# A change to a kernel

A Trainium2 kernel in raw Bass. Each change is traced through the code before it is run; then its result is given, and at the end why.

## The inputs

From the reference program:

~~~python
D_MODEL = 1024
BATCH = 1
SEQ = 256
DEPTH = 2
D_FF = 2816
RET_HEADS = 4
RET_QK_DIM = 128
RET_V_DIM = 128
RET_CHUNK = 128
MLA_HEADS = 8
MLA_NOPE = 64
MLA_ROPE = 32
MLA_V = 64
Q_LORA = 256
KV_LORA = 128
Q_BLOCK = 128
ROPE_THETA = 10000.0
EPS = 1e-6
RET_Q_W = RET_HEADS * RET_QK_DIM
RET_V_W = RET_HEADS * RET_V_DIM
IN_SPLITS = [RET_Q_W, RET_Q_W, RET_V_W, RET_V_W, Q_LORA, KV_LORA, MLA_ROPE]
IN_WIDTH = sum(IN_SPLITS)
IN_OFFSETS = list(np.cumsum(IN_SPLITS)[:-1])
MIX_WIDTH = RET_HEADS * RET_V_DIM + MLA_HEADS * MLA_V
DEPTH_2 = 1
GRID_W = 64
ATTN_HEADS = 8
ATTN_KV_HEADS = 2
GQA_GROUP = ATTN_HEADS // ATTN_KV_HEADS
HEAD_DIM = 64
ROPE_AXIS_DIM = HEAD_DIM // 2
HGRN_HEADS = 4
HGRN_DK = 128
HGRN_DV = 128
HGRN_CHUNK = 32
HGRN_SCALE = HGRN_DK ** -0.5
N_GROUPS = 4
EXPERTS_PER_GROUP = 8
N_EXPERTS = N_GROUPS * EXPERTS_PER_GROUP
TOP_K = 2
D_EXPERT = 512
ATTN_Q_W = ATTN_HEADS * HEAD_DIM
ATTN_KV_W = ATTN_KV_HEADS * HEAD_DIM
HGRN_K_W = HGRN_HEADS * HGRN_DK
def setup_inputs(seed=0):
    out = dict(first_inputs(seed))
    for name, value in second_inputs(seed + 1).items():
        if name != "x":
            out[name + "_2"] = value
    return out
def setup_inputs(seed=0):
    import zlib
    import numpy as np
    out = dict(_drawn_inputs(seed))
    spreads = {}
    factors = {'ret_head_norm': 3.318,
     'q_lat_norm': 7.483,
     'kv_lat_norm': 6.282,
     'qn_nope': 5.081,
     'qn_rope': 8.0,
     'kn_nope': 8.0,
     'kn_rope': 8.0,
     'g_mix_2': 3.902,
     'q_norm_2': 8.0,
     'k_norm_2': 8.0,
     'hgrn_norm_2': 18.97,
     'lb_fwd_2': 3.49,
     'lb_bwd_2': 3.903,
     'b_router_group_2': 30.456,
     'b_router_expert_2': 64.0,
     'g_ffn_2': 8.0,
     'w_router_group_2': 3.465,
     'w_router_expert_2': 3.402,
     'w_exp_gate_2': 3.228,
     'w_exp_up_2': 3.019,
     'w_exp_down_2': 3.013}
    for name, (base, spread) in spreads.items():
        noise = np.random.default_rng([zlib.crc32(name.encode()), seed]).standard_normal(out[name].shape)
        drawn = base * np.exp(spread * noise) if base else spread * noise
        out[name] = __import__('jax').numpy.asarray(drawn.astype(out[name].dtype))
    for name, factor in factors.items():
        out[name] = (out[name] * factor).astype(out[name].dtype)
    return out
~~~

## The kernel

This version passes the check below. Parts that the changes do not touch are left out, as marked.

~~~python
import math
from contextlib import ExitStack
import numpy as np
import concourse.bass as bass
from concourse import mybir
ACT = mybir.ActivationFunctionType
ALU = mybir.AluOpType
F32 = mybir.dt.float32
F32R = mybir.dt.float32r
I32 = mybir.dt.int32
AX = mybir.AxisListType.X
P = 128
D = 1024
S = 256
T = S // P
KC = D // P
# ... lines 17 to 21 left out
HALF = 1024
# ... lines 23 to 25 left out
RH, RD = 4, 128
# ... lines 27 to 31 left out
AH, AKV, AD = 8, 2, 64
GH, GD, GC = 4, 128, 32
# ... lines 34 to 36 left out
NG, EG, NE, FE = 4, 8, 32, 512
BS = 32
Q = P // BS
MAXB = 2 * S // BS + NE
FK = FE // P
LOGITS = NG + NE
RING = 3
def constants():
    lg = np.log(1.0 - 2.0 ** (-5.0 - np.arange(RH, dtype=np.float64)))
    m, c = np.arange(P)[:, None, None], np.arange(S)[None, None, :]
    rel = (c - m).astype(np.float64)
# ... lines 48 to 56 left out
    same = np.arange(P)[:, None] // GC == np.arange(P)[None, :] // GC
    later = np.arange(P)[None, :] >= np.arange(P)[:, None]
    reach = np.stack([same & later, same & later.T], axis=1).astype(np.int32)
    carry = np.broadcast_to((np.arange(HALF) % GC != 0).astype(np.float32), (P, HALF))
    p, k = np.arange(P)[:, None], np.arange(MAXB + 1)[None, :]
    slots = p % BS + BS * k
    ids = np.arange(NE)[None, :]
# ... lines 64 to 71 stand in the diff
TWO_PI = (6.28125, 1.9350051879882812e-3, 3.019916050561733e-7)
PI_BELOW = 3.1415925
def program(nc, a, out, stages):
    with ExitStack() as ctx:
        def sb(name, shape, dt=F32):
            return ctx.enter_context(nc.sbuf_tensor(name, shape, dt))
        def sem(name):
            return ctx.enter_context(nc.semaphore(name))
        base = (nc.sbuf_base + 31) // 32 * 32
        KB = 1024
        def at(name, shape, kb, dt=F32):
            return nc.alloc_sbuf_tensor_at(name, shape, dt, offset=base + int(kb * KB))
# ... lines 84 to 87 left out
        xn = at("xn", [P, T, D], 104)
        hhi = at("hhi", [P, KC, S], 112, F32R)
        hlo = at("hlo", [P, KC, S], 120, F32R)
        gain = at("gain", [P, D], 128)
# ... lines 92 to 153 left out
        gate = [at(f"gate{c}", [P, T, 512], 132 + 4 * c) for c in range(4)]
# ... lines 155 to 162 left out
        sin_m = at("sin_m", [P, T, ROPE // 2], 199.125)
        g_ret = at("g_ret", [P, RH * RD], 199.25)
        g_lat = at("g_lat", [P, LAT], 201.25)
# ... lines 166 to 172 stand in the diff
        both = at("both", [P, T, NE], 122)
        place = at("place", [P, T, 2, NE], 122.25)
        e8 = at("e8", [P, T, NE], 122.75)
        g4 = at("g4", [P, T, 6, NG], 123)
        x8 = at("x8", [P, T, 6, EG], 123.25)
        blocks = at("blocks", [P, 3, NE], 123.75)
        over = at("over", [P, NE, S // BS - 1], 125)
# ... lines 180 to 202 stand in the diff
        freq = at("freq", [P, NF], 144)
        sums = at("sums", [P, 2, MH, T], 205.25)
        bank = [ctx.enter_context(nc.psum_tensor(f"bank{i}", [P, 512], F32)) for i in range(8)]
        Y = bank[0:4]
        GU = bank[4:6]
# ... lines 208 to 217 left out
        xn_ready = sem("xn_ready")
# ... lines 219 to 226 left out
        y_ready = sem("y_ready")
# ... lines 228 to 312 left out
        route_loaded = sem("route_loaded")
# ... lines 314 to 321 left out
        rows_done = sem("rows_done")
        rows_ready = sem("rows_ready")
# ... lines 324 to 339 stand in the diff
        give_step = sem("give_step")
        give_ready = sem("give_ready")
        given = sem("given")
        OPEN = 1
        plan = []
        b0, m0 = 0, SLOTS - 1
        moe = stages[-1][0] == "moe"
# ... lines 347 to 428 left out
        def _(sp):
            sp.dma_start(x[:], a["x"][0].rearrange("(t p) d -> p t d", p=P)).then_inc(x_loaded, 16)
            sp.dma_start(ident[:], a["ident"]).then_inc(x_loaded, 16)
            def load_constants():
                sp.dma_start(pos_i[:], a["positions"]).then_inc(consts_loaded, 16)
                sp.dma_start(freq[:], a["freq"]).then_inc(consts_loaded, 16)
                sp.dma_start(decay[:], a["decay"]).then_inc(consts_loaded, 16)
                sp.dma_start(causal[:], a["causal"]).then_inc(consts_loaded, 16)
            def ffn_batch(i, par, cols, wait):
                _, l, n = plan[i][0]
                wg, wu, wd = (a[f"ffn{n}_w_{w}"] for w in ("gate", "up", "down"))
                for j in range(3):
                    if wait is not None:
                        sp.wait_ge(lo_ready, wait[j])
                    if j < 2:
                        src = (wg, wu)[j][l, :, bass.ds(cols * 2 * P, 2 * P)].rearrange("(k p) f -> p k f", p=P)
                        dst = raw[:, par, j, :].rearrange("p (k f) -> p k f", f=2 * P)
                    else:
                        src = wd[l, bass.ds(cols * 2 * P, 2 * P), :].rearrange("(h p) n -> p h n", p=P)
                        dst = raw[:, par, j, :].rearrange("p (h n) -> p h n", n=D)
                    sp.dma_start(dst, src).then_inc(raw_landed[par][j], 16)
            def mid_batch(i, k, wait):
                par = (plan[i][1] + k) % 2
                for j in range(3):
                    if wait is not None:
                        sp.wait_ge(lo_ready, wait[j])
                    src, n = (mid_jobs(plan[i][0][1]) if plan[i][0][0] == "mid" else mix2_jobs())[3 * k + j]
                    dst = raw[:, par, j, 0:2 * n]
                    if len(src.shape) == 3:
                        dst = dst.rearrange("p (k n) -> p k n", n=src.shape[2])
                    sp.dma_start(dst, src).then_inc(raw_landed[par][j], 16)
            for i, (st, b, m) in enumerate(plan):
                before = [None if i == 0 else last_use(i - 1, batches(i - 1) - 2 + k) for k in range(2)]
                if st[0] == "ffn":
# ... lines 463 to 467 left out
                    with sp.Fori(0, 4) as r:
                        for k in range(2):
                            ffn_batch(i, (b + 3 + k) % 2, r * 2 + (3 + k), [w + r * 12 for w in last_use(i, k + 1)])
                else:
                    for k in range(batches(i)):
                        mid_batch(i, k, before[k] if k < 2 else last_use(i, k - 2))
# ... lines 474 to 486 stand in the diff
                    for k in range(2):
                        for w in last_use(last, batches(last) - 2 + k):
                            sp.wait_ge(lo_ready, w)
                expert(0, 0, None)
                sp.wait_ge(tr_ready, 4 * columns_index(last) + 12)
                expert(2, 2, None)
                sp.wait_ge(x_ready, 4 * last + 4)
                expert(1, 1, None)
                sp.wait_ge(cum_ready, 1)
# ... lines 496 to 501 left out
            sp.wait_ge(x_ready, 4 * len(stages))
            sp.dma_start(out[0].rearrange("(t p) d -> p t d", p=P), x[:]).then_inc(stored, 16)
            sp.wait_ge(stored, 16)
        @block.gpsimd
        def _(gp):
            last_mid = None
            for i, (st, b, m) in enumerate(plan):
                name = {"ffn": f"ffn{st[-1]}_norm", "mid": "mix_norm", "mix2": "g_mix_2"}[st[0]]
                if i:
                    gp.wait_ge(xn_ready, 2 * i)
                gp.dma_start(gain[:], a[name][layer(st):layer(st) + 1, :].broadcast_to([P, D])).then_inc(gain_loaded, 16)
                if st[0] == "mix2":
                    gp.wait_ge(xn_ready, 2 * i + 2)
                    for dst, src in [(axial[:], a["axial"]), (lb_in[:], a["lb_cols"]),
                                     (g_hn[:], a["hgrn_norm_2"][0:1, :].broadcast_to([P, GD]))]:
                        gp.dma_start(dst, src).then_inc(m2_loaded, 16)
                    gp.wait_ge(tr_ready, 4 * columns_index(i) + 4)
                    for dst, src in [(carry[:], a["carry"]), (reach[:], a["reach"])]:
                        gp.dma_start(dst, src).then_inc(late_loaded, 16)
# ... lines 521 to 523 left out
                    for e, src in enumerate((a["q_norm_2"], a["k_norm_2"])):
                        gp.dma_start(g_64[:, e, :], src[0:1, :].broadcast_to([P, AD])).then_inc(late_loaded, 16)
                if st[0] == "mid":
# ... lines 527 to 535 left out
                    ]:
                        gp.dma_start(dst, src.broadcast_to([P, dst.shape[1]])).then_inc(mgain_loaded, 16)
            if moe:
                i = len(plan)
                gp.wait_ge(aqk_ready, 2)
# ... lines 541 to 548 stand in the diff
                ]:
                    gp.dma_start(dst, src).then_inc(route_loaded, 16)
        @block.scalar
        def _(act):
            def split_hi(st, par, value, job, half, m, slot, inc=1):
# ... lines 554 to 556 left out
                src = landed_view(par, st, job, half)
                nc.scalar.activation(slot_view(whi, slot, src), src, ACT.Copy).then_inc(hi_ready, inc)
            def columns(n):
                for g in range(4):
                    t, h = g // 2, g % 2
                    act.wait_ge(tr_ready, 4 * n + g + 1)
                    nc.scalar.activation(hhi[:, 4 * h:4 * h + 4, t * P:(t + 1) * P],
                                         TR[g][:].rearrange("p (k c) -> p k c", c=P),
                                         ACT.Copy).then_inc(hhi_ready, 1)
# ... lines 566 to 569 left out
            def ffn(i):
                st, b, m = plan[i]
                base = 22 * kind_index(i)
                def window(c, o, r, last=False):
# ... lines 574 to 576 left out
                    nc.scalar.activation(th[:, o % 2, :], GU[o % 2][:, 0:S], ACT.Tanh, scale=0.5).then_inc(th_ready, 1)
                    split_hi(st, (b + k) % 2, batch_value(b + k, r), 2, o % 2, m + 3 * c, m + 3 * o, 3 if tail else 1)
                    act.wait_ge(actf_ready, base + c + 1)
                    nc.scalar.activation(act_hi[:, o % 2, :], act_f[:, o % 2, :], ACT.Copy).then_inc(acthi_ready, 1)
# ... lines 581 to 603 left out
            def mixer(i):
# ... lines 605 to 609 left out
                for t in range(T):
                    nc.scalar.activation(b4[:, t, :], bank[t][:, 0:CB], ACT.Copy).then_inc(b4_ready, 1)
# ... lines 612 to 614 left out
                for t in range(T):
                    act.wait_ge(lattr_ready, 2 * z + t + 1)
                    nc.scalar.activation(lat_hi[:, :, t * P:(t + 1) * P],
                                         bank[6 + t][:, 0:LAT].rearrange("p (k c) -> p k c", c=P),
                                         ACT.Copy).then_inc(lathi_ready, 1)
# ... lines 620 to 671 left out
            def mixer2(i):
# ... lines 673 to 679 left out
                def factors(d):
# ... lines 681 to 686 left out
                    last = GC - 1 if d == 0 else 0
# ... lines 688 to 717 left out
                for t in range(T):
                    nc.scalar.activation(g_v[:, t, :], bank[4 + t][:], ACT.Copy).then_inc(v2_ready, 1)
                splits(21)
                product(9)
                for t in range(T):
                    nc.scalar.activation(aqkv[:, t, 0:512], bank[6 + t][:], ACT.Copy).then_inc(aq2_ready, 1)
# ... lines 724 to 727 left out
                for t in range(T):
                    nc.scalar.activation(aqkv[:, t, 512:768], bank[4 + t][:, 0:S], ACT.Copy).then_inc(aq2_ready, 1)
# ... lines 730 to 732 left out
                for t in range(T):
                    nc.scalar.activation(g_g[:, t, :], bank[6 + t][:], ACT.Tanh, scale=0.5).then_inc(hgth_ready, 1)
# ... lines 735 to 749 left out
                for g in range(6):
# ... lines 751 to 753 left out
                    dst = aT_q[0:AD, 4 * e:4 * e + 4, t * P:(t + 1) * P] if e < 2 else aT_k[0:AD, :, t * P:(t + 1) * P]
                    nc.scalar.activation(dst, bank[2 + g % 4][0:AD, 0:n * P].rearrange("p (h c) -> p h c", c=P),
                                         ACT.Copy).then_inc(aT_ready, 1)
# ... lines 757 to 780 left out
            def experts(i):
                n = columns_index(i)
                for g in range(4):
                    t, h = g // 2, g % 2
                    act.wait_ge(tr_ready, 4 * n + g + 1)
                    nc.scalar.activation(hcol[:, 4 * h:4 * h + 4, t * P:(t + 1) * P],
                                         TR[g][:].rearrange("p (k c) -> p k c", c=P), ACT.Copy).then_inc(hhi_ready, 1)
# ... lines 788 to 790 left out
                nc.scalar.activation(x8[:, :, 1, :], x8[:, :, 0, :], ACT.Exp).then_inc(eexp_ready, 1)
                act.wait_ge(rows_done, 1)
# ... lines 793 to 813 stand in the diff
                nc.scalar.activation(turns[:], ang[:], ACT.Sin, scale=0.5).then_inc(sines_ready, 1)
                for (s_, n0, n1) in ((sin_r, 0, RD // 2), (sin_m, RD // 2, NF)):
                    nc.scalar.activation(s_[:], ang[:, :, n0:n1], ACT.Sin).then_inc(sines_ready, 1)
                nc.scalar.preload_act_table(ACT.Tanh)
            nc.scalar.preload_act_table(ACT.Tanh)
            for i, (st, b, m) in enumerate(plan):
# ... lines 820 to 830 left out
        def _(dve):
            steps = [0]
            def link(*ins):
                for step in ins:
                    steps[0] += 1
                    step.then_inc(dve_step, 1)
                dve.wait_ge(dve_step, steps[0])
            def split_lo(st, par, job, half, m, slot, inc=1):
                dve.wait_ge(hi_ready, m + 1)
                src = landed_view(par, st, job, half)
                nc.vector.tensor_tensor(slot_view(wlo, slot, src), src,
                                        slot_view(whi, slot, src).bitcast(F32), ALU.subtract).then_inc(lo_ready, inc)
# ... lines 843 to 856 left out
            def columns(n):
                for g in range(4):
                    t, h = g // 2, g % 2
                    dve.wait_ge(hhi_ready, 4 * n + g + 1)
                    nc.vector.tensor_tensor(hlo[:, 4 * h:4 * h + 4, t * P:(t + 1) * P],
                                            TR[g][:].rearrange("p (k c) -> p k c", c=P),
                                            hhi[:, 4 * h:4 * h + 4, t * P:(t + 1) * P].bitcast(F32),
                                            ALU.subtract).then_inc(hlo_ready, 1)
            def update_x(i, scale):
                dve.wait_ge(y_ready, i + 1)
# ... lines 867 to 871 left out
            def ffn(i):
                st, b, m = plan[i]
                base = 22 * kind_index(i)
                def window(c, o, last=False):
# ... lines 876 to 885 left out
                    nc.vector.tensor_tensor(act_lo[:, o % 2, :], act_f[:, o % 2, :],
                                            act_hi[:, o % 2, :].bitcast(F32), ALU.subtract).then_inc(actlo_ready, 1)
# ... lines 888 to 913 left out
            def mixer(i):
# ... lines 915 to 917 left out
                def rope(t, o, src, ready):
                    c = cos_r[:, t:t + 1, :].broadcast_to([P, 2 * RH, RD // 2])
                    s_ = sin_r[:, t:t + 1, :].broadcast_to([P, 2 * RH, RD // 2])
                    xx = src.rearrange("p (g d) -> p g d", d=RD // 2)
# ... lines 922 to 1049 left out
            def mixer2(i):
# ... lines 1051 to 1072 left out
                def log_sums(d):
# ... lines 1074 to 1079 left out
                    mid, last = (GC // 2, GC - 1) if d == 0 else (GC // 2 - 1, 0)
                    nc.vector.tensor_tensor(chunks(g_t), chunks(g_b), column(g_b, mid), ALU.subtract).then_inc(t2_ready, 1)
                    nc.vector.tensor_tensor(chunks(g_ee[d]), column(g_b, last), chunks(g_b), ALU.subtract).then_inc(t2_ready, 1)
                def weigh(d):
# ... lines 1084 to 1087 left out
                    for n, (h0, h1) in enumerate(halves(d)):
                        to = chunks(g_kh1)[:, :, h0:h1]
# ... lines 1090 to 1096 left out
                def states(d):
                    dve.wait_ge(dec2_ready, d + 1)
                    for s_ in range(NCH - 1):
# ... lines 1100 to 1106 left out
                        src = bank[4 + k % 2]
# ... lines 1108 to 1212 left out
                for t in range(T):
                    nc.vector.tensor_tensor(yy[:, t, 0:512].rearrange("p (h d) -> p h d", d=AD),
                                            bank[t][:].rearrange("p (h d) -> p h d", d=AD),
                                            sums[:, 1, :, t:t + 1].broadcast_to([P, AH, AD]), ALU.mult).then_inc(ya_ready, 1)
# ... lines 1217 to 1223 left out
                for c in range(2):
                    product(24 + c)
                    link(*[nc.vector.scalar_tensor_tensor(h_sq[:, t, :], gate[2 + c][:, t, :], 1.0,
                                                          bank[4 + 2 * c + t][:], ALU.add, ALU.mult) for t in range(T)])
                    for t in range(T):
                        w = merged[:, t, c * 512:(c + 1) * 512]
                        nc.vector.tensor_tensor(w, w, h_sq[:, t, :], ALU.add).then_inc(merged_ready, 1)
                    dve.wait_ge(merged_ready, 2 * c + 2)
# ... lines 1232 to 1249 stand in the diff
                first_slot = route[:, c:c + MAXB + 1]
                c += MAXB + 1
                slot_of = route[:, c:c + MAXB + 1]
                c += MAXB + 1
                limits = route[:, c:c + S // BS - 1]
                c += S // BS - 1
                iota = route[:, c:c + NE]
                V = nc.vector
                def value(j, t=slice(0, T)):
                    return one[:, t, j:j + 1]
                def first_of(hit, tmp, width, o):
                    ids = low[:, 0:width].rearrange("p (o w) -> p o w", o=1).broadcast_to([P, T, width])
# ... lines 1262 to 1268 stand in the diff
                gl = logits[:, :, 0:NG]
                link(V.tensor_reduce(value(0), gl, AX, ALU.max))
                V.tensor_tensor(g4[:, :, 0, :], gl, value(0).broadcast_to([P, T, NG]), ALU.subtract).then_inc(glogits_ready, 1)
# ... lines 1272 to 1287 left out
                V.tensor_tensor(x8[:, :, 0, :], x8[:, :, 5, :], value(4).broadcast_to([P, T, EG]),
                                ALU.subtract).then_inc(elogits_ready, 1)
# ... lines 1290 to 1316 left out
                V.tensor_copy(cum[:, 1:NE + 1], blocks[:, 1, :]).then_inc(cum_ready, 1)
                link(V.tensor_tensor(blocks[:, 0, :], blocks[:, 1, :], blocks[:, 0, :], ALU.subtract))
                dve.wait_ge(cum_ready, 1)
                link(*[V.scalar_tensor_tensor(e8[:, t, :], blocks[:, 0, :], float(BS), bank[5][:, t * NE:(t + 1) * NE],
                                              ALU.mult, ALU.add) for t in range(T)])
                link(*[V.tensor_tensor(place[:, t, e, :], pick[:, t, e, :], e8[:, t, :], ALU.mult) for t in range(T) for e in range(2)])
                link(*[V.tensor_reduce(one[:, t, 2:4], place[:, t, :, :], AX, ALU.add) for t in range(T)])
                for v, col in enumerate((2, 3, 10, 11)):
# ... lines 1325 to 1362 stand in the diff
                pf = small[:, 0, 0:T]
                link(nc.vector.tensor_copy(pf, pos_i[:]))
# ... lines 1365 to 1375 left out
            for i, (st, b, m) in enumerate(plan):
                norm_rows(i)
                if i == 0:
                    first_splits(0)
                columns(columns_index(i))
                if i == 0:
# ... lines 1382 to 1388 stand in the diff
        @block.tensor
        def _(pe):
            def three(o, sh, sl, mh, ml, first, last):
                nc.tensor.matmul(o, sh, mh, start=first, stop=False)
# ... lines 1393 to 1404 left out
            def ffn(i):
                st, b, m = plan[i]
                base = 22 * kind_index(i)
                def gate_up(o, mg, mu, sg_, su_, used=1):
                    for e, (mm, slot) in enumerate([(mg, sg_), (mu, su_)]):
# ... lines 1410 to 1415 left out
                        ins.then_inc(split_used, used if e else 1)
                def down(c, o, mm, slot, first, last, used=1):
# ... lines 1418 to 1425 left out
                    if last:
                        ins.then_inc(y_ready, 1)
                    else:
                        ins.then_inc(split_used, used)
# ... lines 1430 to 1442 left out
            def mixer(i):
                st, b, m = plan[i]
                z = kind_index(i)
                def use(ins, job, half):
                    last = (job, half) == (3 * batches(i) - 1, 1)
                    ins.then_inc(y_ready if last else split_used, 2 if (job, half) == (1, 0) else 1)
# ... lines 1449 to 1519 left out
                for g in range(8):
# ... lines 1521 to 1524 left out
                    src = (q, kf)[o]
# ... lines 1526 to 1555 left out
            def mixer2(i):
                st, b, m = plan[i]
                def use(ins, job, half):
                    last = (job, half) == (3 * batches(i) - 1, 1)
# ... lines 1560 to 1701 left out
            def experts(i):
                for t in range(T):
                    pe.wait_ge(xn_ready, 2 * i + t + 1)
                    for h in range(2):
                        for k in range(4):
                            ins = nc.tensor.transpose(TR[2 * t + h][:, k * P:(k + 1) * P],
# ... lines 1708 to 1730 stand in the diff
                nc.tensor.matmul(bank[5][:, NE:2 * NE], before, both[:, 1, :], start=False, stop=True)
                nc.tensor.matmul(bank[5][:, 2 * NE:3 * NE], ones, both[:, 0, :], start=True, stop=False)
                nc.tensor.matmul(bank[5][:, 2 * NE:3 * NE], ones, both[:, 1, :], start=False, stop=True).then_inc(counts_done, 1)
                pe.wait_ge(diag_ready, 1)
                for h in range(2):
                    ins = nc.tensor.matmul(bank[6 + h][:], ones, diag[:, 4 * h:4 * h + 4, :].rearrange("p v c -> p (v c)"),
# ... lines 1737 to 1778 stand in the diff
                    with pe.Fori(lo, hi) as k:
                        block_of(k, j, (round_ + 1) * 16)
                pe.wait_ge(cum_ready, 1)
                with pe.Fori(0, NE // RING) as r:
                    for j in range(RING):
                        expert(r * RING + j, j, r)
                for e in range(NE // RING * RING, NE):
# ... lines 1786 to 1793 stand in the diff
                columns(columns_index(i), xn, xn_ready, [2 * i + t + 1 for t in range(T)])
                {"ffn": ffn, "mid": mixer, "mix2": mixer2}[st[0]](i)
            if moe:
                experts(len(plan))
STAGES = [st for l in range(DEPTH) for st in (("ffn", l, 1), ("mid", l), ("ffn", l, 2))] + [("mix2",), ("moe",)]
# ... lines 1799 to 1808 stand in the diff
    out = nc.dram_tensor("out", (1, S, D), F32, kind="ExternalOutput").ap()
    program(nc, aps, out, STAGES)
    r = run_bass_kernel_spmd(nc, [{f"in_{k}": v for k, v in arrays.items()}], core_ids=[0])
    return r.results[0]["out"]
~~~

## The check

Each version is built for the chip and then run in the instruction-level simulator with its race detector on. The run must end, and the outputs must be finite and agree with the reference within bounds. A version can fail by a data race, a semaphore race, a deadlock, NaN or inf, wrong values, a read of memory that it has not written, or a refusal by the build. The simulator fills memory that was never written with NaN and refuses most reads of bytes that still belong to an earlier tile.

## Change 1, to the kernel above

~~~diff
--- before.py
+++ after.py
@@ -64,8 +64,7 @@
     parts = [ids - 64, BS * k, slots, BS * np.arange(1, S // BS)[None, :], ids]
     route = np.concatenate([np.broadcast_to(w, (P, w.shape[1])) for w in parts], axis=1).astype(np.float32)
     before = np.triu(np.ones((P, P)), 1)
-    stack = p % BS == np.arange(BS)[None, :]
-    square = np.concatenate([before, np.ones((P, P)), stack], axis=1).astype(np.float32)
+    square = np.concatenate([before, np.ones((P, P))], axis=1).astype(np.float32)
     return {"route": np.ascontiguousarray(route), "square": square, "axial": np.ascontiguousarray(axial.astype(np.float32)), "reach": reach, "carry": np.ascontiguousarray(carry),
             "ident": np.eye(P, dtype=np.float32), "decay": decay.astype(np.float32),
             "causal": mask.astype(np.float32), "freq": np.ascontiguousarray(freq)}
@@ -166,7 +165,8 @@
         g_q = at("g_q", [P, QD], 202.75)
         g_k = at("g_k", [P, QD], 203.125)
         small = at("small", [P, 6, 64], 203.5)
-        expert_w = [[at(f"expert_w{e}{w}", [P, 4 * HALF], kb + 16 * w) for w in range(3)] for e, kb in enumerate((0, 48, 142))]
+        expert_gu = [at(f"expert_gu{e}", [P, KC, Q, 2 * P], kb) for e, kb in enumerate((0, 48, 142))]
+        expert_dn = [at(f"expert_dn{e}", [P, FK, D], kb + 32) for e, kb in enumerate((0, 48, 142))]
         hcol = at("hcol", [P, KC, S], 112)
         logits = at("logits", [P, T, LOGITS], 120)
         pick = at("pick", [P, T, 2, NE], 121)
@@ -180,23 +180,22 @@
         cum = at("cum", [P, NE + 1], 124.25, I32)
         one = at("one", [P, T, 12], 124.5)
         diag = at("diag", [P, 8, P], 126)
-        gu_sb = at("gu_sb", [P, 2, FE], 132)
-        y_sb = at("y_sb", [P, D], 136)
+        y_sb = at("y_sb", [P, D // Q], 136)
         h_e = at("h_e", [P, KC, BS], 140)
-        e_th = at("e_th", [P, FK, BS], 141)
-        e_sg = at("e_sg", [P, FK, BS], 141.5)
-        e_hid = at("e_hid", [P, FK, BS], 190)
-        take = at("take", [P, T, BS], 190.5)
-        take2 = at("take2", [P, T, BS], 190.75)
-        w_router = at("w_router", [P, KC, NE], 200)
-        w_group = at("w_group", [P, KC, NG], 201)
+        e_th = at("e_th", [P, FE // Q], 141)
+        e_sg = at("e_sg", [P, FE // Q], 141.5)
+        e_hid = at("e_hid", [P, FE // Q], 190)
+        e_hidT = at("e_hidT", [P, FK, BS], 190.5)
+        take = at("take", [P, T, BS], 132)
+        hits = at("hits", [P, 2 * T, BS], 132.5)
+        w_router = at("w_router", [P, KC, LOGITS], 200)
         b_router = at("b_router", [P, LOGITS], 201.25)
         route = at("route", [P, 2 * NE + 2 * (MAXB + 1) + S // BS - 1], 192.5)
-        square = at("square", [P, 2 * P + BS], 193.5)
+        square = at("square", [P, 2 * P], 193.5)
         rows4 = at("rows4", [P, 4, S], 194.75)
         give = at("give", [P, S], 198.75)
         give2 = at("give2", [P, S], 191)
-        rel = at("rel", [P, T, 2, MAXB + 1], 202.25)
+        rel = at("rel", [P, 2 * T, MAXB + 1], 202.25)
         pos_i = at("pos_i", [P, T], 205, I32)
         ang = at("ang", [P, T, NF], 142)
         turns = at("turns", [P, T, NF], 143)
@@ -324,16 +323,14 @@
         cum_ready = sem("cum_ready")
         gu_landed = [sem(f"gu_landed{e}") for e in range(RING)]
         down_landed = [sem(f"down_landed{e}") for e in range(RING)]
-        acc_open = sem("acc_open")
         take_step = sem("take_step")
         take_ready = sem("take_ready")
         gathered = sem("gathered")
         he_ready = sem("he_ready")
         gu_done = sem("gu_done")
-        gu_copied = sem("gu_copied")
-        turned = sem("turned")
         eth_ready = sem("eth_ready")
         esg_ready = sem("esg_ready")
+        hid_step = sem("hid_step")
         ehid_ready = sem("ehid_ready")
         ydown_done = sem("ydown_done")
         y_copied = sem("y_copied")
@@ -474,13 +471,16 @@
                         if i == k == 0:
                             load_constants()
             def expert(e, j, used):
-                for w, name in enumerate(("gate", "up", "down")):
-                    src = a[f"w_exp_{name}_2"][0, bass.ds(e, 1)].rearrange("e (p k) n -> p (e k n)", p=P)
-                    if w == 0 and used is not None:
-                        sp.wait_ge(gu_done, used * 2)
-                    if w == 2 and used is not None:
-                        sp.wait_ge(ydown_done, used * 2)
-                    sp.dma_start(expert_w[j][w][:], src).then_inc(gu_landed[j] if w < 2 else down_landed[j], 16)
+                if used is not None:
+                    sp.wait_ge(gu_done, used)
+                for h in range(2):
+                    src = a["exp_gu"][bass.ds(e, 1), :, h * 4096:(h + 1) * 4096].rearrange("e p n -> p (e n)")
+                    dst = expert_gu[j][:, 4 * h:4 * h + 4, :, :].rearrange("p k q n -> p (k q n)")
+                    sp.dma_start(dst, src).then_inc(gu_landed[j], 16)
+                if used is not None:
+                    sp.wait_ge(ydown_done, used)
+                src = a["exp_dn"][bass.ds(e, 1), :, :].rearrange("e p n -> p (e n)")
+                sp.dma_start(expert_dn[j][:].rearrange("p k n -> p (k n)"), src).then_inc(down_landed[j], 16)
             if moe:
                 last = len(plan) - 1
                 if plan:
@@ -541,8 +541,7 @@
                 gp.dma_start(gain[:], a["g_ffn_2"][0:1, :].broadcast_to([P, D])).then_inc(gain_loaded, 16)
                 gp.wait_ge(ya_ready, 2)
                 for dst, src in [
-                    (w_group[:], a["w_router_group_2"][0].rearrange("(p k) n -> p k n", p=P)),
-                    (w_router[:], a["w_router_expert_2"][0].rearrange("(p k) n -> p k n", p=P)),
+                    (w_router[:], a["router"]),
                     (b_router[:, 0:NG], a["b_router_group_2"][0:1, :].broadcast_to([P, NG])),
                     (b_router[:, NG:], a["b_router_expert_2"][0:1, :].broadcast_to([P, NE])),
                     (route[:], a["route"]), (square[:], a["square"]),
@@ -793,21 +792,13 @@
                 for h in range(2):
                     nc.scalar.activation(rows4[:, 2 * h:2 * h + 2, :].rearrange("p v c -> p (v c)"), bank[6 + h][:],
                                          ACT.Copy).then_inc(rows_ready, 1)
-                act.wait_ge(gathered, 1)
-                nc.scalar.activation(h_e[:].rearrange("p k s -> p (k s)"), bank[6][:, 0:KC * BS], ACT.Copy).then_inc(he_ready, 1)
                 act.wait_ge(cum_ready, 1)
                 total = act.value_load(cum[0:1, NE:NE + 1], min_val=NE, max_val=MAXB)
                 with act.Fori(0, total) as k:
-                    act.wait_ge(gu_done, k * 2 + 1)
-                    nc.scalar.activation(gu_sb[:, 0, :], GU[0][:], ACT.Copy).then_inc(gu_copied, 1)
-                    act.wait_ge(turned, k + 1)
-                    nc.scalar.activation(e_th[:].rearrange("p c s -> p (c s)"), bank[7][:, 0:FK * BS], ACT.Tanh,
-                                         scale=0.5).then_inc(eth_ready, 1)
-                    act.wait_ge(gathered, k + 2)
-                    nc.scalar.activation(h_e[:].rearrange("p k s -> p (k s)"), bank[6][:, 0:KC * BS],
-                                         ACT.Copy).then_inc(he_ready, 1)
-                    act.wait_ge(ydown_done, k * 2 + 1)
-                    nc.scalar.activation(y_sb[:, 0:512], GU[0][:], ACT.Copy).then_inc(y_copied, 1)
+                    act.wait_ge(gu_done, k + 1)
+                    nc.scalar.activation(e_th[:], bank[4][:, 0:P], ACT.Tanh, scale=0.5).then_inc(eth_ready, 1)
+                    act.wait_ge(ydown_done, k + 1)
+                    nc.scalar.activation(y_sb[:], bank[5][:, 0:D // Q], ACT.Copy).then_inc(y_copied, 1)
             def sines():
                 nc.scalar.preload_act_table(ACT.Sin)
                 act.wait_ge(angles_ready, 1)
@@ -1232,18 +1223,15 @@
                 columns(columns_index(i) + 2)
                 splits(59)
                 update_x(i, 0.5)
-            def norm_rows(i, permuted=False):
+            def norm_rows(i):
                 dve.wait_ge(squares_ready, 2 * i + 2)
                 link(mean_eps(0, T, D))
                 r = small[:, 3, 0:T]
                 rsqrt(T, r)
                 dve.wait_ge(gain_loaded, 16 * (i + 1))
                 for t in range(T):
-                    to, xx, gg_ = xn[:, t, :], x[:, t, :], gain[:]
-                    if permuted:
-                        to = to.rearrange("p (k c) -> p c k", k=KC)
-                        xx, gg_ = (w.rearrange("p (c k) -> p c k", k=KC) for w in (xx, gg_))
-                    nc.vector.scalar_tensor_tensor(to, xx, r[:, t:t + 1], gg_, ALU.mult, ALU.mult).then_inc(xn_ready, 1)
+                    nc.vector.scalar_tensor_tensor(xn[:, t, :], x[:, t, :], r[:, t:t + 1], gain[:],
+                                                   ALU.mult, ALU.mult).then_inc(xn_ready, 1)
             def experts(i):
                 low = route[:, 0:NE]
                 c = NE
@@ -1262,7 +1250,7 @@
                     link(V.tensor_tensor(tmp, hit, ids, ALU.mult))
                     link(V.tensor_reduce(value(o), tmp, AX, ALU.min))
                     link(V.tensor_tensor(hit, ids, value(o).broadcast_to([P, T, width]), ALU.is_equal))
-                dve.wait_ge(route_loaded, 96)
+                dve.wait_ge(route_loaded, 80)
                 dve.wait_ge(logits_done, 1)
                 link(V.tensor_tensor(logits[:], bank[4][:, 0:T * LOGITS].rearrange("p (t n) -> p t n", t=T),
                                      b_router[:].rearrange("p (o n) -> p o n", o=1).broadcast_to([P, T, LOGITS]), ALU.add))
@@ -1325,38 +1313,36 @@
                     for t in range(T):
                         ins = V.tensor_scalar(diag[:, 2 * v + t, :], ident[:], one[:, t, col:col + 1], None, ALU.mult)
                 ins.then_inc(diag_ready, 1)
-                link(*[V.tensor_tensor(rel[:, t, e, :], one[:, t, 2 + e:3 + e].broadcast_to([P, MAXB + 1]), first_slot, ALU.subtract)
+                link(*[V.tensor_tensor(rel[:, 2 * t + e, :], one[:, t, 2 + e:3 + e].broadcast_to([P, MAXB + 1]), first_slot, ALU.subtract)
                        for t in range(T) for e in range(2)])
-                def tokens_to_slots(k, kk, value_):
-                    for t in range(T):
-                        V.tensor_scalar(take[:, t, :], iota, rel[:, t, 0, kk], None, ALU.is_equal)
-                        ins = V.tensor_scalar(take2[:, t, :], iota, rel[:, t, 1, kk], None, ALU.is_equal)
-                    ins.then_inc(take_step, 1)
+                def tokens_to_slots(kk, value_):
+                    V.tensor_tensor(hits[:], iota.rearrange("p (o s) -> p o s", o=1).broadcast_to([P, 2 * T, BS]),
+                                    rel[:, :, kk].broadcast_to([P, 2 * T, BS]), ALU.is_equal).then_inc(take_step, 1)
                     dve.wait_ge(take_step, value_)
-                    V.tensor_tensor(take[:], take[:], take2[:], ALU.add).then_inc(take_ready, 1)
-                tokens_to_slots(0, slice(0, 1), 1)
-                dve.wait_ge(acc_open, 1)
+                    by_token = hits[:].rearrange("p (t e) s -> p t e s", e=2)
+                    V.tensor_tensor(take[:], by_token[:, :, 0, :], by_token[:, :, 1, :], ALU.add).then_inc(take_ready, 1)
+                def slots_to_columns(value_):
+                    dve.wait_ge(gathered, value_)
+                    V.transpose(h_e[:].rearrange("p k s -> p (k s)"), bank[6][:, 0:D // Q]).then_inc(he_ready, 1)
+                tokens_to_slots(slice(0, 1), 1)
+                slots_to_columns(1)
                 dve.wait_ge(rows_ready, 2)
                 total = dve.value_load(cum[0:1, NE:NE + 1], min_val=NE, max_val=MAXB)
                 with dve.Fori(0, total) as k:
-                    dve.wait_ge(gathered, k + 1)
-                    tokens_to_slots(k + 1, bass.ds(k + 1, 1), k + 2)
-                    dve.wait_ge(gu_done, k * 2 + 2)
-                    V.tensor_copy(gu_sb[:, 1, :], GU[1][:]).then_inc(gu_copied, 1)
+                    tokens_to_slots(bass.ds(k + 1, 1), k + 2)
+                    dve.wait_ge(eth_ready, k + 1)
+                    V.scalar_tensor_tensor(e_sg[:], e_th[:], 1.0, bank[4][:, 0:P], ALU.add, ALU.mult).then_inc(esg_ready, 1)
+                    dve.wait_ge(esg_ready, k + 1)
+                    V.tensor_tensor(e_hid[:], e_sg[:], bank[4][:, P:2 * P], ALU.mult).then_inc(hid_step, 1)
+                    dve.wait_ge(hid_step, k + 1)
+                    V.transpose(e_hidT[:].rearrange("p k s -> p (k s)"), e_hid[:]).then_inc(ehid_ready, 1)
+                    slots_to_columns(k + 2)
                     dve.wait_ge(given, k + 1)
                     V.scalar_tensor_tensor(give[:], rows4[:, 0, :], slot_of[:, bass.ds(k, 1)], rows4[:, 2, :], ALU.is_equal, ALU.mult)
                     V.scalar_tensor_tensor(give2[:], rows4[:, 1, :], slot_of[:, bass.ds(k, 1)], rows4[:, 3, :],
                                            ALU.is_equal, ALU.mult).then_inc(give_step, 1)
                     dve.wait_ge(give_step, k + 1)
                     V.tensor_tensor(give[:], give[:], give2[:], ALU.add).then_inc(give_ready, 1)
-                    dve.wait_ge(eth_ready, k + 1)
-                    V.scalar_tensor_tensor(e_sg[:].rearrange("p c s -> p (c s)"), e_th[:].rearrange("p c s -> p (c s)"), 1.0,
-                                           bank[7][:, 0:FK * BS], ALU.add, ALU.mult).then_inc(esg_ready, 1)
-                    dve.wait_ge(esg_ready, k + 1)
-                    V.tensor_tensor(e_hid[:].rearrange("p c s -> p (c s)"), e_sg[:].rearrange("p c s -> p (c s)"),
-                                    bank[7][:, FK * BS:2 * FK * BS], ALU.mult).then_inc(ehid_ready, 1)
-                    dve.wait_ge(ydown_done, k * 2 + 2)
-                    V.tensor_copy(y_sb[:, 512:D], GU[1][:]).then_inc(y_copied, 1)
                 update_x(i, 1.0)
             def angles():
                 dve.wait_ge(consts_loaded, 64)
@@ -1382,7 +1368,7 @@
                     angles()
                 {"ffn": ffn, "mid": mixer, "mix2": mixer2}[st[0]](i)
             if moe:
-                norm_rows(len(plan), permuted=True)
+                norm_rows(len(plan))
                 nc.vector.memset(give[:], 0.0).then_inc(give_ready, 1)
                 nc.vector.memset(y_sb[:], 0.0).then_inc(y_copied, 1)
                 experts(len(plan))
@@ -1708,23 +1694,24 @@
                                                       xn[:, t, (4 * h + k) * P:(4 * h + k + 1) * P], ident[:])
                         ins.then_inc(tr_ready, 1)
                 pe.wait_ge(hhi_ready, 4 * columns_index(i) + 4)
-                pe.wait_ge(route_loaded, 96)
-                for t in range(T):
-                    for w, c0, c1 in ((w_group, 0, NG), (w_router, NG, LOGITS)):
-                        for k in range(KC):
-                            ins = nc.tensor.matmul(bank[4][:, t * LOGITS + c0:t * LOGITS + c1], hcol[:, k, t * P:(t + 1) * P],
-                                                   w[:, k, :], start=k == 0, stop=k == KC - 1)
+                pe.wait_ge(route_loaded, 80)
+                for t in range(T):
+                    for k in range(KC):
+                        ins = nc.tensor.matmul(bank[4][:, t * LOGITS:(t + 1) * LOGITS], hcol[:, k, t * P:(t + 1) * P],
+                                               w_router[:, k, :], start=k == 0, stop=k == KC - 1)
                 ins.then_inc(logits_done, 1)
                 pe.wait_ge(give_ready, 1)
                 pe.wait_ge(y_copied, 1)
-                def scatter(first, last):
-                    for t in range(T):
-                        for h in range(2):
-                            ins = nc.tensor.matmul(Y[2 * t + h][:], give[:, t * P:(t + 1) * P], y_sb[:, h * 512:(h + 1) * 512],
-                                                   start=first, stop=last, skip_group_check=True)
+                for c in range(4):
+                    nc.tensor.matmul(Y[c][:, 0:2], give[:, 0:P], give[:, 0:2], start=True, stop=False, skip_group_check=True)
+                def scatter(last):
+                    for n, (t, q_) in enumerate([(0, 0), (0, 2), (1, 1), (1, 3), (0, 1), (0, 3), (1, 0), (1, 2)]):
+                        rows_ = slice(BS * q_, BS * (q_ + 1))
+                        ins = nc.tensor.matmul(Y[2 * t + q_ // 2][:, (q_ % 2) * S:(q_ % 2 + 1) * S], give[rows_, t * P:(t + 1) * P],
+                                               y_sb[rows_, :], start=False, stop=last and n >= 4, tile_position=(BS * q_, 0),
+                                               skip_group_check=True)
                     return ins
-                scatter(True, False).then_inc(acc_open, 1)
-                before, ones, stack = square[:, 0:P], square[:, P:2 * P], square[:, 2 * P:]
+                before, ones = square[:, 0:P], square[:, P:2 * P]
                 pe.wait_ge(picks_ready, 1)
                 nc.tensor.matmul(bank[5][:, 0:NE], before, both[:, 0, :], start=True, stop=True)
                 nc.tensor.matmul(bank[5][:, NE:2 * NE], ones, both[:, 0, :], start=True, stop=False)
@@ -1737,42 +1724,36 @@
                                            start=True, stop=True)
                 ins.then_inc(rows_done, 1)
                 def gather():
-                    for k in range(KC):
-                        for t in range(T):
-                            ins = nc.tensor.matmul(bank[6][:, k * BS:(k + 1) * BS], xn[:, t, k * P:(k + 1) * P], take[:, t, :],
-                                                   start=t == 0, stop=t == 1)
+                    for t in range(T):
+                        for q_ in range(Q):
+                            ins = nc.tensor.matmul(bank[6][BS * q_:BS * (q_ + 1), 0:D // Q], take[:, t, :],
+                                                   xn[:, t, q_ * (D // Q):(q_ + 1) * (D // Q)], start=t == 0, stop=t == 1,
+                                                   tile_position=(0, BS * q_))
                     ins.then_inc(gathered, 1)
                 pe.wait_ge(take_ready, 1)
                 pe.wait_ge(rows_ready, 2)
                 gather()
                 def block_of(k, j, landed):
-                    wg, wu, wd = (expert_w[j][w][:].rearrange("p (k n) -> p k n", k=n) for w, n in enumerate((KC, KC, FK)))
                     pe.wait_ge(gu_landed[j], landed * 2)
                     pe.wait_ge(he_ready, k + 1)
-                    pe.wait_ge(y_copied, k * 2 + 1)
-                    for o, w in enumerate((wg, wu)):
-                        for c in range(KC):
-                            q_ = c % Q
-                            ins = nc.tensor.matmul(GU[o][BS * q_:BS * (q_ + 1), :], h_e[:, c, :], w[:, c, :], start=c < Q, stop=c >= Q,
-                                                   tile_position=(0, BS * q_))
-                        ins.then_inc(gu_done, 1)
-                    pe.wait_ge(give_ready, k + 1)
-                    scatter(False, False).then_inc(given, 1)
-                    pe.wait_ge(gu_copied, k * 2 + 2)
-                    for o in range(2):
-                        for c in range(FK):
-                            lhs = gu_sb[:, o, :].rearrange("p (m c) -> p c m", c=FK)[:, c, :]
-                            ins = nc.tensor.matmul(bank[7][:, (FK * o + c) * BS:(FK * o + c + 1) * BS], lhs, stack, start=True, stop=True)
-                    ins.then_inc(turned, 1)
+                    for c in range(KC):
+                        for q_ in range(Q):
+                            ins = nc.tensor.matmul(bank[4][BS * q_:BS * (q_ + 1), 0:2 * P], h_e[:, c, :], expert_gu[j][:, c, q_, :],
+                                                   start=c == 0, stop=c == KC - 1, tile_position=(0, BS * q_))
+                    ins.then_inc(gu_done, 1)
                     pe.wait_ge(take_ready, k + 2)
                     gather()
+                    pe.wait_ge(give_ready, k + 1)
+                    pe.wait_ge(y_copied, k + 1)
+                    scatter(False).then_inc(given, 1)
                     pe.wait_ge(down_landed[j], landed)
                     pe.wait_ge(ehid_ready, k + 1)
-                    for h in range(2):
-                        for c in range(FK):
-                            ins = nc.tensor.matmul(GU[h][BS * c:BS * (c + 1), :], e_hid[:, c, :], wd[:, c, h * 512:(h + 1) * 512],
-                                                   start=True, stop=True, tile_position=(0, BS * c))
-                        ins.then_inc(ydown_done, 1)
+                    for c in range(FK):
+                        for q_ in range(Q):
+                            ins = nc.tensor.matmul(bank[5][BS * q_:BS * (q_ + 1), 0:D // Q], e_hidT[:, c, :],
+                                                   expert_dn[j][:, c, q_ * (D // Q):(q_ + 1) * (D // Q)],
+                                                   start=c == 0, stop=c == FK - 1, tile_position=(0, BS * q_))
+                    ins.then_inc(ydown_done, 1)
                 def expert(e, j, round_):
                     lo = pe.value_load(cum[0:1, bass.ds(e, 1)], min_val=0, max_val=MAXB)
                     hi = pe.value_load(cum[0:1, bass.ds(e + 1, 1)], min_val=1, max_val=MAXB)
@@ -1786,8 +1767,8 @@
                     expert(e, e % RING, e // RING)
                 total = pe.value_load(cum[0:1, NE:NE + 1], min_val=NE, max_val=MAXB)
                 pe.wait_ge(give_ready, total + 1)
-                pe.wait_ge(y_copied, total * 2 + 1)
-                scatter(False, True).then_inc(y_ready, 1)
+                pe.wait_ge(y_copied, total + 1)
+                scatter(True).then_inc(y_ready, 1)
             pe.wait_ge(x_loaded, 32)
             nc.tensor.transpose(bank[0][:, 0:P], ident[:], ident[:]).then_inc(split_used, OPEN)
             for i, (st, b, m) in enumerate(plan):
@@ -1799,10 +1780,17 @@
 def kernel(**inputs):
     import concourse.bacc as bacc
     from concourse.bass_utils import run_bass_kernel_spmd
-    arrays = {k: np.ascontiguousarray(v) for k, v in inputs.items() if not k.startswith("lb_")}
+    packed = ("w_exp_gate_2", "w_exp_up_2", "w_exp_down_2", "w_router_group_2", "w_router_expert_2")
+    arrays = {k: np.ascontiguousarray(v) for k, v in inputs.items() if not k.startswith("lb_") and k not in packed}
     arrays["positions"] = np.ascontiguousarray(np.asarray(inputs["positions"])[0].reshape(T, P).T)
     bounds = np.stack([np.asarray(inputs["lb_fwd_2"]), np.asarray(inputs["lb_bwd_2"])])
     arrays["lb_cols"] = np.ascontiguousarray(bounds.reshape(2, 2, GH, GD).transpose(3, 0, 1, 2))
+    gate, up, down, group, expert = (np.asarray(inputs[k])[0] for k in packed)
+    gu = np.stack([w.reshape(NE, Q, KC, BS, Q, P).transpose(0, 1, 3, 2, 4, 5) for w in (gate, up)], axis=5)
+    arrays["exp_gu"] = np.ascontiguousarray(gu.reshape(NE, P, 2 * KC * FE))
+    arrays["exp_dn"] = np.ascontiguousarray(down.reshape(NE, Q, FK, BS, D).transpose(0, 1, 3, 2, 4).reshape(NE, P, FK * D))
+    router = np.concatenate([group, expert], axis=1)
+    arrays["router"] = np.ascontiguousarray(router.reshape(KC, P, LOGITS).transpose(1, 0, 2))
     arrays.update(constants())
     nc = bacc.Bacc("TRN2", target_bir_lowering=False, num_devices=1)
     aps = {k: nc.dram_tensor(f"in_{k}", v.shape, mybir.dt.from_np(v.dtype), kind="ExternalInput").ap() for k, v in arrays.items()}
~~~

### Trace

1. Hunks in order.
- Constants: `square` drops `stack` and becomes [128, 256].
- Layout: `expert_gu`/`expert_dn` replace `expert_w`. `y_sb` is [P, 256], `e_th`/`e_sg`/`e_hid` are [P, 128], `e_hidT` is new, `take` moves to 132 and `hits` is new at 132.5. `w_router` is [P, 8, 36] and `rel` is [P, 4, 49].
- Semaphores: `acc_open`, `gu_copied` and `turned` go; `hid_step` comes.
- SP `expert`: two gate/up DMAs and one down DMA; waits are `used` instead of `used * 2`.
- Pool: five routing loads.
- ACT: `h_e` and `gu_sb` copies go; tanh reads bank 4 and the y copy reads bank 5.
- DVE: plain norm, hits/take, transposes of bank 6 and `e_hid`, new loop order.
- PE: one router group per t, an opening matmul, row-tiled scatter, column-tiled gather, gate/up and down.
- Host: `exp_gu`, `exp_dn` and `router` are packed.

2. Do the new ranges overlap? `expert_gu` is 8·4·256·4 = 32768 B and `expert_dn` is 4·1024·4 = 16384 B. The slots are 0–48, 48–96 and 142–190 KiB. `e_hid` is 190–190.5, `e_hidT` 190.5–191, `give2` 191–192. `take` is 132–132.25, `hits` 132.5–133, `y_sb` 136–137, `h_e` 140–141, `e_th` and `e_sg` 141–142. `w_router` is 1152 B, ending at 201.125 before `b_router` at 201.25. `rel` is 784 B, ending below 203.02, before `small` at 203.5. `gate0` at 132–136 has its printed reader on DVE, before `update_x` of mix2, and `take` comes much later on DVE. No live overlap is printed.

3. Routing loads: `w_router`, two `b_router`, `route`, `square` are 5·16 = 80, matching both waits. `router.reshape(KC, P, LOGITS).transpose(1, 0, 2)` puts feature 128k+p at [p, k]; `hcol[p, k]` comes from transposing `xn[:, t, k*P:...]`, now unpermuted. Group columns come first, as `logits[:, :, 0:NG]` expects. Each logits group finishes before the next `start`, which clears bits and leaves data.

4. Does the feature order survive the transposes? Gather puts slot s, feature 256q+n in bank 6 at [32q+s, n]. The Trainium skill says the DVE transpose works on independent 32×32 blocks, so `h_e[32q+i, k, s]` is feature 256q+32k+i. The host reshape (NE, Q, KC, BS, Q, P), transposed to (NE, Q, BS, KC, Q, P), puts that feature on partition 32q+i. The stack at axis 5 gives gate 0:128 and up 128:256 in each output quarter; 8·4·2·128 = 8192 = 2·8·512. The DMA halves are 4·4·256 = 4096 columns each. This agrees.

5. Down: bank 4 at [32q+s, f] is hidden 128q+f. The transpose yields `e_hidT[32q+i, c, s]` = hidden 128q+32c+i, and `down.reshape(NE, Q, FK, BS, D)` uses the same order. Bank 5 at [32q+s, n] is output 256q+n. Scatter sends quarter q to `Y[2t+q//2]`, columns (q%2)·256, the right place. `slots = p % BS + BS * k` repeats in every quadrant, so `give[rows_]` is valid for each q. `rel[:, 2t+e]` matches the `(t e)` view of `hits`.

6. Are the accumulator bits right? `Y[c][:, 0:2]` starts with M = 128, clearing the bank on all four quadrants and writing zeros from memset `give`. At k=0, scatter with zero `give` and `y_sb` overwrites columns 2:512 and adds to 0:2. Later trips accumulate. Gather, gate/up and down each start once per quadrant, in separate quadrants; the `start` in q=1 does not clear q=0. Consistent.

7. Could row tiles meet in one Y bank? The order is q=0 to bank 0, q=2 to 1, q=1 to 2, q=3 to 3, then q=1 to 0, q=3 to 1, q=0 to 2, q=2 to 3. The Trainium skill's PSUM page warns that different row tiles writing one bank × quadrant at once collide. The fifth shares row tile 1 with the third, so its stream follows the third's, which started no earlier than the first's and has the same 256 columns. The sixth follows the fourth likewise. The seventh starts after the fifth, thus after the third has streamed; the eighth follows the sixth. Full-row matmuls separate whole scatters. The order spaces the writes, though no semaphore does; some risk remains.

8. Loop values, k=0. DVE initially gives `take_ready` 1, PE gathers (`gathered` 1), and DVE transposes (`he_ready` 1). In the loop DVE gives `take_ready` 2 and waits `eth_ready` 1. PE needs `he_ready` 1, gives `gu_done` 1; ACT gives `eth_ready` 1. PE needs `take_ready` 2, gives `gathered` 2. It then needs `give_ready` 1 and `y_copied` 1, both from memsets, gives `given` 1, and needs `ehid_ready` 1. DVE gives that, then `he_ready` 2, then waits `given` 1 and gives `give_ready` 2. ACT meets `ydown_done` 1 and gives `y_copied` 2. At k=20 each count shifts by 20: he 21, take 22, give 21, y 21. With total 48, k=47 reads `rel` column 48 of 49, and the final waits are 49 and 49. No cycle.

9. Reuse of PSUM. Bank 4 for k+1 waits `he_ready` k+2, issued by DVE behind `e_hid`, whose completion `hid_step` was awaited; DVE had awaited ACT's tanh. Bank 5 for k+1 is behind `y_copied` k+2. Bank 6's next gather is behind `he_ready`. The initial rows copies leave banks 6 and 7 before `rows_ready` 2. ACT and DVE readers of bank 4 are chained by `eth_ready`.

10. Reuse of SBUF, with the removed `acc_open` wait. `give` is next written after `given` 1, whose matmul follows the opening ones; the skill states that matmuls complete in order. `h_e` is rewritten after `gathered` k+2, behind gate/up k. `take` is rewritten after `gathered` k+1; the next `hits` write is also behind that chain, since PE waited on the add's `take_ready`. `e_hid` and `e_hidT` are rewritten only after `eth_ready` k+2, which follows `gu_done` k+2, behind down k. `e_th` waits the same count and `e_sg` has been read. `y_sb` is written after `ydown_done`, behind scatter k.

11. SP: `gu_done` now increments once per block, so waiting `used` replaces `used * 2`; `ydown_done` likewise. The call sites are left out, but the halved counts match their unit. `gu_landed` reaches 32 per round, matching `landed * 2`; the next round is issued only after those blocks ran.

12. Operands: each DVE instruction has at most one PSUM tensor. PE writes stay in one bank. Gather, gate/up and down pair column positions with output partitions; scatter pairs row positions 0/32/64/96 with operand partitions. The fp32 transpose from PSUM writes matching 32-multiple shapes.

13. Forecast: a pass. The riskiest access is the row-tiled scatter into shared Y banks, closed by the order `(0, 0), (0, 2), (1, 1), (1, 3), (0, 1), ...`. The residual doubt is a checker stricter about row tiles.

Verdict before the run: it passes the check (chance of passing: 80 in 100).

### Result

The version failed with a data race.

~~~text
PsumBankConflict: PSUM bank conflict (core 0): PE WRITE(bank0) and the earlier PE WRITE(bank0) both use PSUM bank 0, partitions 0-31, and nothing orders them: the earlier instruction is PE instruction #7733 and engine PE is only synchronized with PE instructions through #7692. PSUM collision: two Tensor Engine matmuls from different row tiles (stationary operands at SBUF partitions 0 and 32, tiling mode 32x128) write the same PSUM bank quadrant (partitions 0-127 and 0-127) without ordering. The PE array runs different row tiles of one tiling mode concurrently; on trn2 this is NRT error 1004 (PSUM_COLLISION) at 4 or more fp32 columns per matmul and silently wrong sums at 1-2 columns.
Prior Instruction I-8881 :  PE Matmult wait:S[y_copied]>=R[PE_tmp_8833] out=[dt.float32@bank0_set:[[512, 128], [1, 256]]] in=[dt.float32@y_sb_158_set:[[256, 32], [1, 256]], dt.float32@give_171_set:[[256, 32], [1, 128]]] start_tensor_calc=False stop_tensor_calc=False tile_size=(32, 128) tile_position=(0, 0) 
Current Instruction I-8885 :  PE Matmult out=[dt.float32@bank0_set+256:[[512, 128], [1, 256]]] in=[dt.float32@y_sb_158_set+8192:[[256, 32], [1, 256]], dt.float32@give_171_set+8192:[[256, 32], [1, 128]]] start_tensor_calc=False stop_tensor_calc=False tile_size=(32, 128) tile_position=(32, 0) 
~~~

## Trying a fix

Step 7 found this pairing but rested on issue order. I-8881 is `(0, 0)`, row tile 0, bank0 columns 0:256; I-8885 is `(0, 1)`, row tile 32, offset 256. PE is synchronized only through #7692, before #7733. A completion wait must separate the two fours, curing all four Y banks.

~~~diff
--- before.py
+++ after.py
@@ -338,4 +338,5 @@
         give_ready = sem("give_ready")
         given = sem("given")
+        half_given = sem("half_given")
         OPEN = 1
         plan = []
@@ -1705,6 +1706,9 @@
                 for c in range(4):
                     nc.tensor.matmul(Y[c][:, 0:2], give[:, 0:P], give[:, 0:2], start=True, stop=False, skip_group_check=True)
-                def scatter(last):
+                def scatter(last, value_):
                     for n, (t, q_) in enumerate([(0, 0), (0, 2), (1, 1), (1, 3), (0, 1), (0, 3), (1, 0), (1, 2)]):
+                        if n == 4:
+                            ins.then_inc(half_given, 1)
+                            pe.wait_ge(half_given, value_)
                         rows_ = slice(BS * q_, BS * (q_ + 1))
                         ins = nc.tensor.matmul(Y[2 * t + q_ // 2][:, (q_ % 2) * S:(q_ % 2 + 1) * S], give[rows_, t * P:(t + 1) * P],
@@ -1746,5 +1750,5 @@
                     pe.wait_ge(give_ready, k + 1)
                     pe.wait_ge(y_copied, k + 1)
-                    scatter(False).then_inc(given, 1)
+                    scatter(False, k + 1).then_inc(given, 1)
                     pe.wait_ge(down_landed[j], landed)
                     pe.wait_ge(ehid_ready, k + 1)
@@ -1769,5 +1773,5 @@
                 pe.wait_ge(give_ready, total + 1)
                 pe.wait_ge(y_copied, total + 1)
-                scatter(True).then_inc(y_ready, 1)
+                scatter(True, total + 1).then_inc(y_ready, 1)
             pe.wait_ge(x_loaded, 32)
             nc.tensor.transpose(bank[0][:, 0:P], ident[:], ident[:]).then_inc(split_used, OPEN)
~~~

The first four matmuls use four different banks, and so do the last four; `half_given` now orders the fours. Successive scatters are ordered by `given`, DVE and `give_ready`. The count is k + 1 in the loop and total + 1 at the end, one increment per scatter, so PE never waits on later work. A net of two semaphores had been freed, so one more fits. The remaining risk is a later fault that the race hid, such as feature order or group flags. Chance of passing: 86 in 100.

The patched version passed the check.

The run confirms that a completion wait between the two fours clears the conflict and brings out no second fault; the patched version was not run on a chip. It cures the fault, since the wait counts the first four's completion. It gives up any overlap between the fours, and PE issues nothing during the wait. In the loop, the first four could instead be issued before `gather()`, with the wait after it.

## Why change 1 failed

The PSUM page of the Trainium skill decides the case: software must synchronise two TensorE writes from different row tiles of one tiling mode into one bank × quadrant. Queue order does not count, and neither do disjoint columns, since each of these writes covers all 128 partitions. Before the change `scatter` used full-height matmuls with no `tile_position`, so no two row tiles existed in it. The same page records error 1004 for such overlapping writes on trn2; whether this spacing of three matmuls would overlap on a chip was not run.

The trace in hindsight. Step 7 went wrong. It found the pair, quoted the warning, then closed it with "The order spaces the writes, though no semaphore does". It took the shared row tile of the third and fifth entries, and the equal 256-column streams of the first and third, as grounds that the first had finished. That is a timing estimate, not a synchronised order. Reading `scatter` for a wait before its fifth entry shows none: one `then_inc(given, 1)` follows the whole list.

Its line that full-row matmuls separate whole scatters leans on issue order too. What orders one scatter behind the one before is the chain from `given` through DVE to `give_ready`, which PE waits for.

Step 13 repeated the slip by naming the issue order as what closes the risk. Step 10's use of completion order for `give` concerns a semaphore on the last matmul, a different question.

Step 2 also has a slip that plays no part in this failure. The printed DVE reader takes `gate[2 + c]`, which is `gate2` and `gate3`; no reader of `gate0` is printed, so its clearance from `take` rests on left-out lines.

To carry over. When a change row-tiles matmuls with `tile_position=(32i, 32j)`, list which row tile writes which PSUM bank and quadrant. Between two different row tiles of one tiling mode that share a bank × quadrant, require on PE a wait that follows from the completion of the earlier write, or an explicit drain; a staggered issue order and disjoint columns do not count.
